# A change to a kernel

A Trainium2 kernel in raw Bass. Each change is traced through the code before it is run; then its result is given, and at the end why.

## The inputs

From the reference program:

~~~python
D_MODEL = 1024
BATCH = 1
SEQ = 512
DEPTH = 1
PLE_DIM = 256
RMS_EPS = 1e-6
RWKV_HEADS = 8
RWKV_HEAD_DIM = 64
RWKV_WIDTH = RWKV_HEADS * RWKV_HEAD_DIM
DECAY_LORA = 64
AAA_LORA = 64
GATE_LORA = 128
GN_EPS = 64e-5
RWKV_COLS = 3 * RWKV_WIDTH + DECAY_LORA + AAA_LORA + GATE_LORA
DIFF_HEADS = 4
DIFF_HEAD_DIM = 64
DIFF_QK_WIDTH = DIFF_HEADS * 2 * DIFF_HEAD_DIM
DIFF_V_DIM = 2 * DIFF_HEAD_DIM
DIFF_V_WIDTH = DIFF_HEADS * DIFF_V_DIM
DIFF_COLS = 2 * DIFF_QK_WIDTH + DIFF_V_WIDTH
ROPE_THETA = 10000.0
Q_BLOCK = 128
GATE_COLS = 2 * D_MODEL
IN_COLS = RWKV_COLS + DIFF_COLS + GATE_COLS
N_GROUPS = 4
EXPERTS_PER_GROUP = 8
N_EXPERTS = N_GROUPS * EXPERTS_PER_GROUP
TOP_K = 2
EXPERT_FF = 512
ROW_BLOCK = 128
DEPTH_2 = 2
GRID_W = 64
CTX_LEN = 256
EPS = 1e-6
N_MOD = 6
A_HEADS = 8
A_KV_HEADS = 2
A_GROUP = A_HEADS // A_KV_HEADS
A_HEAD_DIM = 64
A_WIDTH = A_HEADS * A_HEAD_DIM
A_KV_WIDTH = A_KV_HEADS * A_HEAD_DIM
A_SCALE = A_HEAD_DIM ** -0.5
B_GROUPS = 4
def setup_inputs(seed=0):
    out = dict(first_inputs(seed))
    for name, value in second_inputs(seed + 1).items():
        if name != "x":
            out[name + "_2"] = value
    return out
def setup_inputs(seed=0):
    import zlib
    import numpy as np
    out = dict(_drawn_inputs(seed))
    spreads = {}
    factors = {'rwkv_ln_b': 4.137,
     'lambda_k1': 2.88,
     'lambda_q2': 3.226,
     'lambda_k2': 4.467,
     'b_group': 3.788,
     'b_expert_router': 3.394,
     'norm_ple': 2.911,
     'norm_mix_g_2': 2.849,
     'a_q_gain_2': 8.0,
     'a_k_gain_2': 8.0,
     'pool_scale_2': 3.295,
     'na_rel_bias_2': 5.908,
     'moe_b_group_2': 36.584,
     'moe_b_expert_2': 28.186}
    for name, (base, spread) in spreads.items():
        noise = np.random.default_rng([zlib.crc32(name.encode()), seed]).standard_normal(out[name].shape)
        drawn = base * np.exp(spread * noise) if base else spread * noise
        out[name] = jnp.asarray(drawn.astype(out[name].dtype))
    for name, factor in factors.items():
        out[name] = (out[name] * factor).astype(out[name].dtype)
    return out
~~~

## The kernel

This version passes the check below. Parts that the changes do not touch are left out, as marked.

~~~python
import math
from contextlib import ExitStack
import numpy as np
import concourse.bass as bass
from concourse import mybir
ALU = mybir.AluOpType
ACT = mybir.ActivationFunctionType
AX = mybir.AxisListType
F32 = mybir.dt.float32
F32R = mybir.dt.float32r
I32 = mybir.dt.int32
U32 = mybir.dt.uint32
P = 128
D = 1024
KD = D // P
SEQ = 512
CTXL = 256
XT0 = CTXL // P
NT = SEQ // P
NTA = NT + XT0
# ... lines 21 to 28 left out
NE = 32
FF = 512
KF = FF // P
NG = 4
# ... lines 33 to 35 left out
HALF = P // 2
TOKS = 4
FIRST = {(NT, False): (17, 2), (NTA, True): (14, 4), (NT, True): (15, 3)}
# ... lines 39 to 59 left out
T_END = T_KEYP + 1
# ... lines 61 to 73 left out
        for step in range(NE):
# ... lines 75 to 80 left out
        for step in range(len(self.fixed), NE):
# ... lines 82 to 116 left out
    halves = 2 * (p % HALF) + p // HALF
# ... lines 118 to 151 left out
class Scope:
    used = []
# ... lines 154 to 166 left out
    def sb(self, name, shape, dt=F32):
        return self.stack.enter_context(self.nc.sbuf_tensor(f"{self.name}_{name}", shape, dt, side=self.side))
# ... lines 169 to 172 left out
    def sem(self, name):
        self.sems.append(self.nc.alloc_semaphore(f"{self.name}_{name}"))
        return self.sems[-1]
# ... lines 176 to 179 left out
        self.eng, self.sem, self.n = eng, sem, 0
# ... lines 181 to 193 left out
def bc_row(ap, n):
    return ap.rearrange("(a n) -> a n", a=1).to_broadcast([P, n])
def norm_phase(nc, name, xs, tab, gain, hT=None, htok=None, mods=None, ahead=None, columns=None, mix=None, out=None):
    n = len(xs)
    with Scope(nc, name) as s:
        kinds = []
# ... lines 200 to 206 left out
        which = [[k for k, m in enumerate(kinds) if m is mods[t]][0] for t in range(n)]
# ... lines 208 to 213 left out
        H = htok if htok is not None else s.sb("h", [P, n, D])
        sq = s.sb("sq", [P, D])
        ss = s.sb("ss", [P, 3, n])
        pt = [s.ps(f"pt{i}", 2) for i in range(2)]
        ssq_done, ms_done, root_done, h_done = (s.sem(k) for k in ("ssq", "ms", "root", "h"))
        t_done, evac_a, evac_v, v_own = (s.sem(k) for k in ("t", "eva", "evv", "vown"))
# ... lines 220 to 336 left out
        self.raw = [s.sb(f"{name}first{i}", [P, 1, 512]) for i in range(count)]
        self.raw_in = [s.sem(f"{name}first{i}") for i in range(count)]
# ... lines 339 to 351 left out
    index = {j: i for i, j in enumerate(jobs)}
# ... lines 353 to 363 left out
        first = ahead.raw if ahead else []
        raw = first + [s.sb(f"raw{i}", [P, 1, 512]) for i in range(RAW - len(first))]
        w = [s.pair(f"w{i}", [P, 1, 512]) for i in range(RING)]
        banks = [s.ps(f"acc{i}") for i in range(BANKS)]
        raw_in = (ahead.raw_in if ahead else []) + [s.sem(f"raw{i}") for i in range(RAW - len(first))]
        hi_done, lo_done, mm_done, own, pre_in = (s.sem(k) for k in ("hi", "lo", "mm", "own", "pre"))
# ... lines 370 to 447 left out
def linear(lhs, nk, tiles, W, cols, evac, on="v", behind=None):
    return dict(lhs=lhs, nk=nk, tiles=tiles, W=W, cols=cols, evac=evac, on=on, behind=behind)
def transpose_phase(nc, name, src, nt, nk, dst, tab, ahead=None):
    G = min(nk, 4)
# ... lines 452 to 454 left out
        t_done, hi_done, lo_done = s.sem("t"), s.sem("hi"), s.sem("lo")
# ... lines 456 to 484 left out
def heads_phase(nc, name, tab, items, T, pool=None, clear=None):
    with Scope(nc, name) as s:
# ... lines 487 to 495 left out
        loaded, sq_done, summed, ss_done, root_done, y_done, t_done, evac, evac_lo = (
            s.sem(k) for k in ("ld", "sq", "sum", "ss", "root", "y", "t", "evac", "evlo"))
        pair = isinstance(items[0]["dst"](items[0]["tiles"][0]), tuple)
        own = s.sem("own")
# ... lines 500 to 519 left out
        def _(v):
# ... lines 521 to 525 left out
                link(v.tensor_scalar(gains[i][:, :], gains[i][:, :], it["scale"], None, ALU.mult))
# ... lines 527 to 554 left out
            for j, (i, t) in enumerate(jobs):
# ... lines 556 to 563 left out
                root = st2[:, j, 0:h].rearrange("p (h e) -> p h e", e=2).unsqueeze(3).to_broadcast(full)
# ... lines 565 to 611 left out
def difference_phase(nc, name, tab, qT, kT, value, nlam, o, clear):
    jobs = [(h, t) for h in range(4) for t in range(NT)]
    nj = len(jobs)
    with Scope(nc, name) as s:
# ... lines 616 to 622 left out
        sm = s.sb("sum", [P, nj, 2])
        rs = s.sb("rsum", [P, nj, 2])
        share = s.sb("share", [P, nj])
        s_done, max_done, exp_done, mix_done, t_done, ev, pv_done, post_done, own = (
# ... lines 627 to 669 left out
        def _(act):
            for j in range(nj + 3):
                if j >= 3:
# ... lines 673 to 675 left out
                    act.activation(o[:, t, h * P:(h + 1) * P], psO[i % 2][:, 0:P], ACT.Copy,
                                   scale=rs[:, i, 0:1]).then_inc(post_done, 1)
# ... lines 678 to 714 left out
def attend_phase(nc, name, tab, slots, nk, start, prob, row, bias=None):
# ... lines 716 to 724 left out
    with Scope(nc, name) as s:
        psS = s.ps("score", 4)
        ring = [s.ps(f"turned{i}") for i in range(3)]
# ... lines 728 to 731 left out
        bs, on = row
        s_done = [s.sem(f"s{e}") for e in E]
        t_done, ev_done = ([s.sem(f"{k}{i}") for i in range(3)] for k in ("t", "ev"))
        max_done, exp_done, pv_done, rs_done, w_done, b_done, b_out, norm_done, oh_done, ol_done, own = (
# ... lines 736 to 789 left out
        def _(pe):
            def scores(p):
# ... lines 792 to 794 left out
                for n, (lo, width, key) in enumerate(sl["parts"]):
                    for z, (qz, kz) in enumerate(((0, 0), (0, 1), (1, 0))):
                        for e in E:
                            k = key(e)[kz]
                            to = psS[:, 1024 * e + lo:1024 * e + lo + width]
# ... lines 800 to 851 left out
        def _(act):
# ... lines 853 to 857 left out
            def exps(p, e):
# ... lines 859 to 865 left out
                act.activation(prob[2 * (p % 2) + e][:, 0:sl["n"]], psS[:, 1024 * e + start:1024 * e + start + sl["n"]], ACT.Exp,
                               scale=-1.0 if bias else 1.0, bias=nm[:, i:i + 1], accum_out=sm[:, i:i + 1]).then_inc(exp_done, 1)
# ... lines 868 to 905 left out
                v.tensor_tensor_reduce(near, near, sl["add"](inner[u % 2][e], edge[e]), 1.0, cm[:, i:i + 1], ALU.add, ALU.min,
                                       nm[:, i:i + 1]).then_inc(max_done, 1)
# ... lines 908 to 930 left out
def feature_phase(nc, name, hT, W, jobs, RAW=2, shift=None):
    RING, BANKS = 2, 4
    LATE = 2 if isinstance(jobs[0][3], tuple) else 1
    PARTS = 4
# ... lines 935 to 937 left out
    with Scope(nc, name) as s:
        raw = [s.sb(f"raw{i}", [P, KD, 256]) for i in range(RAW)]
        w = [s.pair(f"w{i}", [P, KD, 256]) for i in range(RING)]
        banks = [s.ps(f"acc{i}") for i in range(BANKS)]
        raw_in = [[s.sem(f"w{i}{j}") for j in range(PARTS)] for i in range(RAW)]
        hi_done, lo_done, mm_done, ev, ev_hi = (s.sem(k) for k in ("hi", "lo", "mm", "ev", "evh"))
        pair = isinstance(jobs[0][3], tuple)
# ... lines 945 to 1019 left out
                            v.tensor_scalar(keep[:, :], shift["rows"], -1.0, 1.0, ALU.mult, ALU.add).then_inc(kept, 1)
# ... lines 1021 to 1058 left out
def rwkv_prepare(nc, tab, rt, clear, pr, KR, BT, KDT, Vt, KDt, Bt, PC, bonus, gate):
# ... lines 1060 to 1063 left out
    with Scope(nc, "rr") as s:
# ... lines 1065 to 1071 left out
        low_done, lora_mm, lora_ev, sq_done, ss_mm, root_done, inv_done, wide_done, rn_done = (
# ... lines 1073 to 1075 left out
        t_done, t_ev, g_mm, g_ev, pc_done, v_own = (s.sem(k) for k in ("td", "te", "gm", "ge", "pc", "vo"))
# ... lines 1077 to 1079 left out
        def _(act):
# ... lines 1081 to 1091 left out
            def move(n):
# ... lines 1093 to 1095 left out
                act.activation(dst[:, :, i * P:(i + 1) * P], psT[n % 2][:, :].rearrange("p (t d) -> p t d", t=NT), ACT.Copy,
                               scale=(-1.0 if kind == "b" else 1.0)).then_inc(t_ev, 1)
# ... lines 1098 to 1225 left out
def rwkv_chunks(nc, tab, rtab, KR, BT, KDT, U):
    HALF = [slice(CH * q, CH * q + CH) for q in range(2)]
# ... lines 1228 to 1255 left out
    with Scope(nc, "ri") as s:
        G, BU, NB = 2, 8, 4
# ... lines 1258 to 1263 left out
        lt_done, m1, y_done, m2, x_done = ([s.sem(f"{k}{i}") for i in range(G)] for k in ("lt", "m1", "y", "m2", "x"))
# ... lines 1265 to 1269 left out
        def _(pool):
            for b, l in steps:
# ... lines 1272 to 1276 left out
                pool.tensor_tensor(LT[g][:, :, :], U[:, BU * b:BU * b + BU, 0, :], mask, ALU.mult).then_inc(lt_done[g], 1)
        @block.tensor
        def _(pe):
# ... lines 1280 to 1289 left out
            def first(b, l):
                g, n, _ = at(b, l)
                pe.wait_ge(lt_done[g], n + 1)
                pe.wait_ge(y_done[g], n)
                pe.wait_ge(x_done[g], n)
                for j in range(BU):
                    for r in HALF:
                        mm = pe.matmul(p1[g][r, j * CH:(j + 1) * CH], LT[g][r, j, :], X[g][r, 0, j, :], start=True, stop=True)
                mm.then_inc(m1[g], 1)
# ... lines 1299 to 1329 left out
        def _(v):
            eye = rtab[:, R_EYE:R_EYE + CH].unsqueeze(1).to_broadcast([P, BU, CH])
            for b, l in steps:
# ... lines 1333 to 1335 left out
                if l == 0:
                    v.wait_ge(lt_done[g], n + 1)
# ... lines 1338 to 1347 left out
def rwkv_scan(nc, tab, A, U, KR, Vt, KDt, Bt, PC, y, bonus, gate, GL, AG):
    HALF = [slice(CH * q, CH * q + CH) for q in range(2)]
    with Scope(nc, "rs") as s:
# ... lines 1351 to 1356 left out
        st_done, r_mm, r_ev, u_mm, u_ev, ys_mm, y_mm, y_ev, s_mm, own = (
            s.sem(k) for k in ("st", "rm", "re", "um", "ue", "ysm", "ym", "ye", "sm", "own"))
# ... lines 1359 to 1362 left out
        def _(sp):
            sp.dma_start(lw[:, :], bc_row(A["rwkv_ln_w"], RW)).then_inc(ld, 16)
            sp.dma_start(lb[:, :], bc_row(A["rwkv_ln_b"], RW)).then_inc(ld, 16)
# ... lines 1366 to 1461 left out
def rwkv_finish(nc, A, y, GL, AG, gate, nlam, lam_init):
    with Scope(nc, "rf") as s:
# ... lines 1464 to 1466 left out
        ld, dd, ee, cd, sd, ss, root, own = (s.sem(k) for k in ("ld", "dd", "ee", "cd", "sd", "ss", "root", "own"))
        block = s.block()
        @block.sync
        def _(sp):
            for i, n in enumerate(("lambda_q1", "lambda_k1", "lambda_q2", "lambda_k2")):
                sp.dma_start(r[:, i, :], bc_row(A[n], HD)).then_inc(ld, 16)
        @block.scalar
        def _(act):
# ... lines 1475 to 1477 left out
            act.wait_ge(ss, 1)
            act.activation(st[:, 2, :], st[:, 1, :], ACT.Sqrt).then_inc(root, 1)
# ... lines 1480 to 1482 left out
        def _(v):
            link = Chain(v, own)
# ... lines 1485 to 1488 left out
            for t, e in enumerate(every):
                v.tensor_reduce(st[:, 0, e], heads(y, t), AX.X, ALU.add).then_inc(own, 1)
            link.n += NT
            v.wait_ge(own, link.n)
# ... lines 1493 to 1495 left out
            for t, e in enumerate(every):
                v.wait_ge(sd, t + 1)
                v.tensor_reduce(st[:, 1, e], heads(sq, t), AX.X, ALU.add).then_inc(own, 1)
            link.n += NT
            v.wait_ge(own, link.n)
            v.tensor_scalar(st[:, 1, :], st[:, 1, :], 1.0 / HD, GN_EPS, ALU.mult, ALU.add).then_inc(ss, 1)
# ... lines 1502 to 1505 left out
            v.wait_ge(root, 1)
# ... lines 1507 to 1514 left out
def route_phase(nc, name, tab, xs, gain, mods, wg, bg, we, be, hbuf, stream, R, plan):
    n = len(xs)
    NL = 8 + NE
    with Scope(nc, name) as s:
        kinds = []
        for m in mods or [(gain, None)]:
            if not any(m is k for k in kinds):
                kinds.append(m)
# ... lines 1523 to 1535 stand in the diff
        gi, ei = s.sb("gi", [P, n, 8], U32), s.sb("ei", [P, n, 8], U32)
        gf = s.sb("gf", [P, n])
        pen = s.sb("pen", [P, n, NG])
        emk = s.sb("emk", [P, n, NG, EPG])
        ef = s.sb("ef", [P, 2, n])
        W = plan.n_pass
# ... lines 1542 to 1553 left out
        shift = s.sb("shift", [P, 1])
# ... lines 1555 to 1557 left out
        ge = s.sb("ge", [P, n, NG])
        gs, e2 = s.sb("gs", [P, n]), s.sb("e2", [P, n])
        big = s.sb("big", [P, NE, n])
        nb, inc_, dlt = (s.sb(k, [P, NE]) for k in ("nb", "inc", "dlt"))
        sf = s.sb("sf", [P, 2, n])
        of = s.sb("of", [P, MAXOV])
        pt = [s.ps(f"pt{i}", 2) for i in range(2)]
        psL = [s.ps(f"L{i}") for i in range(2)]
        LT = [s.sb(f"LT{i}", [P, P]) for i in range(2)]
        fold = s.sb("fold", [P, NL])
# ... lines 1568 to 1575 stand in the diff
        order_done, turn_mm, tid_done, src_done = (s.sem(k) for k in ("order", "turn", "tid", "src"))
        plan_tab, plan_in = s.sb("plan", [P, T_END]), s.sem("plan")
        ident = tab[:, C_IDENT:C_IDENT + P]
        io = tab[:, C_IO:C_IO + NE]
        block = s.block()
        @block.sync
# ... lines 1582 to 1605 stand in the diff
            for i in range(2):
                stream.gather(pool, i, hbuf, n, R)
        @block.tensor
        def _(pe):
            def logits(t):
                pe.wait_ge(evac, 2 * t + 2)
                if t >= 2:
                    pe.wait_ge(l_read, t - 1)
                for k in range(KD):
                    at_row = 64 * (k % 2)
                    mm = pe.matmul(psL[t % 2][at_row:at_row + NL, 0:P], wr[:, k, :], hT[t % 2][:, k, :], start=(k < 2),
                                   stop=(k >= KD - 2), skip_group_check=True)
                mm.then_inc(lt_done, 1)
            def by_token(t):
                if t == 0:
                    pe.wait_ge(fold_done, 1)
                pe.wait_ge(lt_out, 2 * t + 2)
                pe.matmul(psL[t % 2][:, P:P + NL], LT[t % 2][0:64 + NL, :], fold[0:64 + NL, :], start=True, stop=True
                          ).then_inc(lg, 1)
            for t in range(n):
# ... lines 1626 to 1638 stand in the diff
                    by_token(t - 2)
            logits(n - 1)
            by_token(n - 2)
            by_token(n - 1)
            pe.wait_ge(oh_done, 1)
            pe.matmul(psC[:, 0:(n + 1) * NE], tab[:, C_ONES:C_ONES + P], run[:, :, :], start=True, stop=False)
            pe.matmul(psC[:, 0:n * NE], tab[:, C_TRI:C_TRI + P], oh01[:, :, :], start=False, stop=True).then_inc(c_mm, 1)
# ... lines 1646 to 1658 left out
        def _(act):
            link = Chain(act, a_own)
            def square(t):
                if t:
                    act.wait_ge(ssq_done, t)
                act.activation(sq[:, :], xs[t], ACT.Square, accum_out=ss[:, 0, t:t + 1]).then_inc(ssq_done, 1)
            def turned(t):
                for half in range(2):
                    act.wait_ge(t_done, 2 * t + half + 1)
                    if t >= 2:
                        act.wait_ge(lt_done, t - 1)
                    act.activation(hT[t % 2][:, 4 * half:4 * half + 4, :],
                                   pt[t % 2][:, half * 512:(half + 1) * 512].rearrange("p (k t) -> p k t", k=4),
                                   ACT.Copy).then_inc(evac, 1)
            def small(t):
                act.wait_ge(lt_done, t + 1)
                if t == 0:
                    act.wait_ge(fold_done, 1)
                else:
                    act.wait_ge(lg, max(t - 1, 1))
                for half in range(2):
                    act.activation(LT[t % 2][64 * half:64 * half + NL, :], psL[t % 2][64 * half:64 * half + NL, 0:P], ACT.Copy
                                   ).then_inc(lt_out, 1)
            square(0)
            for t in range(n):
                act.wait_ge(ms_done, t + 1)
                act.activation(ss[:, 2, t:t + 1], ss[:, 1, t:t + 1], ACT.Sqrt).then_inc(root_done, 1)
# ... lines 1686 to 1699 left out
        def _(v):
            link = Chain(v, own)
            def mean(t):
                v.wait_ge(ssq_done, t + 1)
                v.tensor_scalar(ss[:, 1, t:t + 1], ss[:, 0, t:t + 1], 1.0 / D, EPS, ALU.mult, ALU.add).then_inc(ms_done, 1)
            def norm(t):
                i = which[t]
                v.wait_ge(root_done, t + 1)
                link(v.reciprocal(ss[:, 0, t:t + 1], ss[:, 2, t:t + 1]))
                v.wait_ge(rows_in[i], 32 if SH[i] is not None else 16)
                to = tok[t % TOKS]
# ... lines 1711 to 1721 stand in the diff
                v.tensor_tensor(L[:, t, :], psL[t % 2][:, P:P + NL], br[:, :], ALU.add).then_inc(l_read, 1)
                v.wait_ge(l_read, t + 1)
                link(v.max(gm[:, t, :], L[:, t, 0:8]))
                link(v.max_index(gi[:, t, :], gm[:, t, :], L[:, t, 0:8]))
            def choose(a, b):
                T = b - a
                link(v.tensor_copy(gf[:, a:b], gi[:, a:b, 0]))
                link(v.tensor_tensor(pen[:, a:b, :], io[:, 0:NG].unsqueeze(1).to_broadcast([P, T, NG]),
                                     gf[:, a:b].unsqueeze(2).to_broadcast([P, T, NG]), ALU.not_equal))
                link(v.tensor_scalar(pen[:, a:b, :], pen[:, a:b, :], NEG, None, ALU.mult))
                link(v.tensor_tensor(emk[:, a:b, :, :], L[:, a:b, 8:NL].rearrange("p t (g j) -> p t g j", j=EPG),
                                     pen[:, a:b, :].unsqueeze(3).to_broadcast([P, T, NG, EPG]), ALU.add))
# ... lines 1734 to 1741 left out
                for t in range(a, b):
                    ins = v.tensor_tensor(run[:, t + 1, :], run[:, t, :], oh01[:, t, :], ALU.add)
                    if t < n - 1:
                        link(ins)
                    else:
                        ins.then_inc(oh_done, 1)
            v.memset(wr[:, :, NG:8], 0.0).then_inc(padded, 1)
            v.memset(br[:, NG:8], NEG).then_inc(padded, 1)
            for z in LT:
                link(v.memset(z[:, :], 0.0))
            v.tensor_tensor(fold[:, :], tab[:, C_IDENT:C_IDENT + NL], tab[:, C_IDENT + 64:C_IDENT + 64 + NL], ALU.add
                            ).then_inc(fold_done, 1)
            link(v.memset(run[:, 0, :], 0.0))
            if plan.sorted:
                link(v.memset(turn[:, NE:NE + 1], float(NE)))
            mean(0)
            for t in range(n):
                if t + 1 < n:
# ... lines 1760 to 1766 stand in the diff
                group(t)
            choose(0, n - 2)
            group(n - 2)
            group(n - 1)
            choose(n - 2, n)
            v.tensor_tensor(ge[:, :, :], L[:, :, 0:NG], gm[:, :, 0:1].to_broadcast([P, n, NG]), ALU.subtract).then_inc(a_in, 1)
# ... lines 1773 to 1776 left out
            spread = lambda row: row.unsqueeze(1).to_broadcast([P, 2 * n, NE])
# ... lines 1778 to 1780 left out
            v.wait_ge(plan_in, 16)
            v.wait_ge(c_mm, 2 if plan.sorted else 1)
            cnt = psC[:, n * NE:(n + 1) * NE]
            if plan.sorted:
                link(v.scalar_tensor_tensor(out=key[0:NE, :], in0=cnt[0:NE, :], scalar=float(NE), in1=plan_tab[0:NE, T_KEYS:T_KEYS + NE],
                                            op0=ALU.mult, op1=ALU.add))
                link(v.scalar_tensor_tensor(out=mine[0:NE, :], in0=psI[0:NE, 192:193], scalar=float(NE),
                                            in1=plan_tab[0:NE, T_KEYP:T_KEYP + 1], op0=ALU.mult, op1=ALU.add))
# ... lines 1789 to 1791 left out
                v.tensor_scalar(order[0:NE, 0:NE], plan_tab[0:NE, T_RANK:T_RANK + NE], place[0:NE, 0:1],
# ... lines 1793 to 1799 left out
            if plan.sorted:
# ... lines 1801 to 1807 left out
                link(v.tensor_scalar(shift[:, :], top, -1.0, float(NE), ALU.mult, ALU.add))
                link(v.scalar_tensor_tensor(out=beyond[:, :, :], in0=pos[:, :, :], scalar=float(P), in1=beyond[:, :, :],
                                            op0=ALU.is_ge, op1=ALU.mult))
                v.scalar_tensor_tensor(out=late[:, :, :, 0], in0=beyond[:, :, :], scalar=float(-P), in1=pos[:, :, :],
                                       op0=ALU.mult, op1=ALU.add).then_inc(own, 1)
                v.scalar_tensor_tensor(out=spare[:, :, :], in0=beyond[:, :, :], scalar=float(-HALF), in1=spare[:, :, :],
                                       op0=ALU.mult, op1=ALU.add).then_inc(own, 1)
                v.scalar_tensor_tensor(out=pass_[:, :, :], in0=beyond[:, :, :], scalar=shift[:, 0:1], in1=ef[:, :, :],
                                       op0=ALU.mult, op1=ALU.add).then_inc(own, 1)
                link.n += 3
                v.wait_ge(own, link.n)
# ... lines 1819 to 1832 left out
            if plan.sorted:
                v.tensor_copy(stream.perm[:, :], turn[:, 0:NE]).then_inc(own, 1)
# ... lines 1835 to 1868 left out
            v.tensor_copy(R.slots[:, :, :], sf[:, :, :]).then_inc(own, 1)
            v.tensor_scalar(R.rel[:, :, :], sf[:, :, :], float(-W * P), None, ALU.add).then_inc(own, 1)
# ... lines 1871 to 1875 left out
            v.tensor_copy(R.ovid[:, :], of[:, :]).then_inc(own, 1)
            v.tensor_copy(R.nov[:, :], inc_[:, NE - 1:NE]).then_inc(own, 1)
# ... lines 1878 to 1892 left out
class Stream:
    PER = 6
    COLS = KD * FF // 2
    def __init__(self, s, w1, w3, w2, plan, table, first, more, onward):
        self.plan, self.table, self.n_first = plan, table, first
        self.xin = [s.sb(f"xin{i}", [P, D]) for i in range(2)]
        self.x_in = [s.sem(f"xin{i}") for i in range(2)]
        self.perm = s.sb("perm", [P, NE], I32)
        self.ring, self.onward = first + more, onward
        total = 6 * NE
        self.end = {slot: max(q for q in range(total) if q % self.ring == slot) for slot in range(self.ring)}
# ... lines 1904 to 1912 stand in the diff
        parts += [w2.rearrange("e (p k) n -> e p (k n)", p=P)[:, :, i * self.COLS:(i + 1) * self.COLS] for i in range(2)]
        self.src = parts
        self.pieces = []
        for step in range(NE + 1):
            if step < NE:
                self.pieces += [(step, 0), (step, 1)]
            if step:
                self.pieces += [(step - 1, 4), (step - 1, 5)]
            if step < NE:
                self.pieces += [(step, 2), (step, 3)]
# ... lines 1923 to 1925 left out
                self.uses += [(q, 0), (q, 1)]
            if q:
                self.uses += [(q - 1, 4), (q - 1, 5)]
            if q < plan.n_pass:
                self.uses += [(q, 2), (q, 3)]
        self.index = {use: q + 1 for q, use in enumerate(self.uses)}
        self.last = {step: q for q, (step, column) in enumerate(plan.order)}
# ... lines 1933 to 1944 stand in the diff
        rows = self.plan.width[column]
        pool.indirect_dma_start(out=self.xin[q % 2][0:rows, :], out_offset=None, in_=hbuf[0:n * P, :],
                                in_offset=bass.IndirectOffsetOnAxis(ap=R.src[0:rows, column:column + 1], axis=0),
                                bounds_check=n * P - 1, oob_is_err=False).then_inc(self.x_in[q % 2], 16)
    def freed(self, place):
        step, j = self.fetched[place]
        return self.index[self.last[step], j]
    def have(self, pe, q, j):
        q = self.place[self.plan.order[q][0], j]
        pe.wait_ge(self.raw_in[q % self.ring], 16 * (q // self.ring + 1))
        return self.raw[q % self.ring]
def experts_phase(nc, name, tab, stream, n, hbuf, ybuf, R):
    hb = hbuf.rearrange("(b p) d -> b p d", p=P)
    yb = ybuf.rearrange("(b p) d -> b p d", p=P)
    yh = ybuf.rearrange("r (h d) -> (r h) d", h=2)
    ident = tab[:, C_IDENT:C_IDENT + P]
    plan = stream.plan
    N = plan.n_pass
    wide = [plan.width[column] == P for step, column in plan.order]
    UP = 3
    at_bank = [sum(2 if w else 1 for w in wide[:s]) for s in range(N)]
# ... lines 1966 to 1972 stand in the diff
        y = [s.sb(f"y{i}", [P, D]) for i in range(2)]
        pu = [s.ps(f"up{i}") for i in range(UP)]
        ph, px, py = s.ps("hT"), s.ps("xT", 2), s.ps("y", 2)
        at = [s.sb(f"at{i}", [P, P]) for i in range(2)]
        used, xt_done, x_out, sig_done, h_done, ht_done, ht_out, y_done = (
            s.sem(k) for k in ("used", "xt", "xo", "sig", "h", "ht", "hto", "yd"))
        y_out = [s.sem(f"yo{i}") for i in range(2)]
        ov_free, ov_half, ov_at, ov_used, ov_x, ov_up, ov_sig, ov_h, ov_turn, ov_ht, ov_mm, ov_y, moved = (
            s.sem(f"ov{k}") for k in ("free", "half", "at", "used", "x", "up", "sig", "h", "turn", "ht", "mm", "y", "moved"))
        ov_tile = [s.sem(f"ovtile{i}") for i in range(2)]
        ov_in = [s.sem(f"ovin{i}") for i in range(stream.PER)]
        ov_raw = [raw[slot] for slot in stream.spare]
        flag, ov_over = s.sb("flag", [P, 1]), s.sem("ovover")
# ... lines 1986 to 1995 stand in the diff
                    e = sp.value_load(stream.perm[0:1, step:step + 1], min_val=0, max_val=NE - 1)
                    src = stream.src[j][bass.ds(e, 1), :, :].rearrange("e p n -> p (e n)")
                sp.dma_start(raw[q % stream.ring][:, :], src).then_inc(stream.raw_in[q % stream.ring], 16)
            for slot in stream.row_slots:
                sp.wait_ge(used, stream.freed(stream.end[slot]))
            stream.onward.load_rows(sp)
            nov = sp.value_load(R.nov[0:1, 0:1], min_val=0, max_val=MAXOV)
            with sp.If(nov > 0):
                with sp.Fori(0, nov) as j:
                    e = sp.value_load(R.ovid[0:1, bass.ds(j, 1)], min_val=0, max_val=NE - 1)
                    sp.wait_ge(ov_free, sp.snap(16 * j + 16))
                    for t in range(n):
                        if t >= 2:
                            sp.wait_ge(ov_used, sp.snap(n * j + t - 1))
                        sp.dma_start(xin[t % 2][:, :], hb[t]).then_inc(ov_tile[t % 2], 16)
                        if t == 1:
                            for i in range(stream.PER):
                                src = stream.src[i][bass.ds(e, 1), :, :].rearrange("e p n -> p (e n)")
                                sp.dma_start(ov_raw[i][:, :], src).then_inc(ov_in[i], 16)
        @block.gpsimd
        def _(pool):
# ... lines 2017 to 2026 left out
            for q in range(N):
                if q + 2 < N:
                    pool.wait_ge(xt_done, q + 1)
                    stream.gather(pool, q + 2, hbuf, n, R)
# ... lines 2031 to 2034 left out
            for t in range(stream.onward.DEEP):
                stream.onward.gather(pool, t)
        @block.tensor
        def _(pe):
            def turn_x(q):
# ... lines 2040 to 2043 left out
                cols = xin[q % 2][0:rows, :].rearrange("t (p k) -> t k p", k=KD)
                for k in range(KD):
                    mm = pe.transpose(px[:, k * rows:(k + 1) * rows], cols[:, k, :], tab[0:rows, C_IDENT:C_IDENT + rows])
                mm.then_inc(xt_done, 1)
            def turn_h(q):
                pe.wait_ge(h_done, q + 1)
                rows = P if wide[q] else HALF
                cols = h[0:rows, :].rearrange("t (p k) -> t k p", k=KF)
# ... lines 2052 to 2054 left out
            def up(q, half, ks):
                x = xT[q % 2]
                if wide[q]:
                    for z in range(2):
# ... lines 2059 to 2064 left out
                        if k == 3:
                            mm.then_inc(used, 1)
                else:
                    w = [stream.have(pe, q, 2 * half + z) for z in range(2)]
                    out = pu[banks_of[q][0]]
                    for k in ks:
                        kk = 4 * half + k
                        for z in range(2):
# ... lines 2073 to 2075 left out
                            if k == 3:
                                mm.then_inc(used, 1)
            def down(q):
# ... lines 2079 to 2081 left out
                for j in range(2):
# ... lines 2083 to 2092 left out
                    mm.then_inc(used, 1)
            turn_x(0)
            for q in range(N + 1):
                if q < N:
                    pe.wait_ge(x_out, q + 1)
                    if free_after[q]:
                        pe.wait_ge(h_done, free_after[q])
# ... lines 2100 to 2117 left out
            with pe.If(nov > 0):
                with pe.Fori(0, nov) as j:
                    for t in range(n):
                        pe.wait_ge(ov_tile[t % 2], 8 * n * j + 16 * (t // 2 + 1))
                        pe.wait_ge(ov_at, n * j + t + 1)
                        cols = xin[t % 2][:, :].rearrange("t (p k) -> t k p", k=KD)
# ... lines 2124 to 2137 left out
                    cols = h[:, :].rearrange("t (p k) -> t k p", k=KF)
# ... lines 2139 to 2152 left out
        def _(act):
            def take_x(q):
                act.wait_ge(xt_done, q + 1)
                cols = KD * (P if wide[q] else HALF)
                act.activation(xT[q % 2][:, 0:cols], px[:, 0:cols], ACT.Copy).then_inc(x_out, 1)
            def gate(q):
                act.wait_ge(used, stream.index[q, 2])
                if q:
                    act.wait_ge(h_done, q)
# ... lines 2162 to 2172 left out
            with act.If(nov > 0):
                with act.Fori(0, nov) as j:
# ... lines 2175 to 2179 left out
                    act.activation(hT[:, :], ph[:, :], ACT.Copy).then_inc(ov_ht, 1)
# ... lines 2181 to 2188 left out
        def _(v):
            def take_h(q):
                v.wait_ge(ht_done, q + 1)
                cols = KF * (P if wide[q] else HALF)
                v.tensor_copy(hT[:, 0:cols], ph[:, 0:cols]).then_inc(ht_out, 1)
            def take_y(q):
                v.wait_ge(used, stream.index[q, 5])
                if q >= 2:
                    v.wait_ge(y_out[q % 2], 16 * (q // 2))
                cols = D if wide[q] else D // 2
                v.tensor_copy(y[q % 2][:, 0:cols], py[:, 0:cols]).then_inc(y_done, 1)
            def product(q):
                v.wait_ge(sig_done, q + 1)
                v.wait_ge(used, stream.index[q, 3])
# ... lines 2203 to 2205 left out
                v.tensor_tensor(h[0:rows, :], sg[0:rows, :], pu[banks_of[q][-1]][0:rows, :], ALU.mult).then_inc(h_done, 1)
# ... lines 2207 to 2233 left out
def moe(nc, name, tab, R, xs, gain, mods, wg, bg, we, be, w1, w3, w2, hbuf, ybuf, plan, table, onward):
    first, more = FIRST[len(xs), plan.sorted]
    with Scope(nc, name) as o:
        stream = Stream(o, w1, w3, w2, plan, table, first, more, onward)
        route_phase(nc, name + "r", tab, xs, gain, mods, wg, bg, we, be, hbuf, stream, R, plan)
        experts_phase(nc, name + "e", tab, stream, len(xs), hbuf, ybuf, R)
class Combine:
    DEEP = 3
    def __init__(self, nc, name, R, ybuf, mods, gates=None):
        self.R, self.ybuf, self.mods, self.gates = R, ybuf, mods, gates
        self.rows, self.kinds = [], []
# ... lines 2245 to 2251 left out
        many = len(self.rows) + sum(1 if sh is None else 2 for sc, sh in self.kinds)
# ... lines 2253 to 2255 left out
        self.SC, self.SH = [], []
        for sc, sh in self.kinds:
# ... lines 2258 to 2261 left out
        self.rows_in = [s.sem(f"rows{i}") for i in range(len(self.kinds))]
# ... lines 2263 to 2267 left out
        self.xs = xs
        self.first = [s.sb(f"first{i}", [P, D]) for i in range(2)]
        self.first_done, self.used = s.sem("first"), s.sem("used")
    def load_rows(self, sp):
        for i, (sc, sh) in enumerate(self.kinds):
# ... lines 2273 to 2304 left out
class Modulation:
    COLS = 2048
# ... lines 2307 to 2309 left out
    def side(self, s, groups, ring, first=False):
# ... lines 2311 to 2313 left out
        self.m, self.groups, self.ring, self.with_c = m, groups, ring, first
# ... lines 2315 to 2317 left out
        self.row = self.bias
# ... lines 2319 to 2322 left out
        self.c_in, self.b_in, self.silu, self.mm_done, self.row_done, self.one_done, self.gain_done, self.stored = (
            s.sem(f"ada{k}") for k in ("c", "b", "silu", "mm", "row", "one", "gain", "out"))
# ... lines 2325 to 2428 left out
class PoolSide:
# ... lines 2430 to 2433 left out
        self.w, self.sc = s.sb("poolw", [P, 4, P]), s.sb("poolsc", [P, 4])
# ... lines 2435 to 2467 left out
    def scalar(self, act, j):
# ... lines 2469 to 2475 left out
        if 0 <= j - 2 < len(self.units):
            g, k = self.units[j - 2]
            act.wait_ge(self.m2, j - 1)
            act.activation(self.parts[k]["dst"][0][:, g, :], self.ps2[k][:, 0:self.parts[k]["nt"] * P], ACT.Copy,
                           scale=self.sc[:, g:g + 1]).then_inc(self.hi, 1)
# ... lines 2481 to 2497 left out
def subln_phase(nc, tab, o, w, factor):
    n = NT * 4
    with Scope(nc, "sub") as s:
# ... lines 2501 to 2503 left out
        ld, ms, rt, own = (s.sem(k) for k in ("ld", "ms", "rt", "own"))
# ... lines 2505 to 2536 left out
def first_mixer(nc, tab, A, xs, dram, modulation):
    with Scope(nc, "m1", clear=True) as m:
# ... lines 2539 to 2542 left out
        hT = m.pair("hT", [P, KD, SEQ])
        norm_phase(nc, "n1", xs, tab, A["norm_mix"], hT=hT)
        win = A["w_in"]
        with Scope(nc, "m2") as f:
# ... lines 2547 to 2552 left out
            with Scope(nc, "m3") as q:
                pr = q.sb("pr", [P, 14, SEQ])
                rt = RwkvTables(q, A, rtab)
                feature_phase(nc, "rp", hT, win[:, 0:1792], [(m, 0, SEQ, pr[:, m, :], 1.0) for m in range(14)], RAW=1,
                              shift=dict(load=rt.load, came=rt.par_in, loads=96, rows=rt.par[:, 0:14], mu=rt.col))
# ... lines 2558 to 2567 left out
        with Scope(nc, "m5") as q:
# ... lines 2569 to 2581 left out
            heads_phase(nc, "h1", tab, [
                dict(src=part(0), heads=8, tiles=range(NT), gain=A["q_norm"], rope=lambda t: t, rope_src=rope, axes=1,
                     scale=0.125, dst=turned(qT)),
                dict(src=part(512), heads=8, tiles=range(NT), gain=A["k_norm"], rope=lambda t: t, rope_src=None, axes=1,
                     scale=1.0, dst=turned(kT))], SEQ, clear=clear)
# ... lines 2587 to 2610 left out
def ple(nc, tab, A, xs, modulation, mix):
    allt = lambda c: range(NT)
    with Scope(nc, "pl") as m:
        hT = m.pair("hT", [P, KD, SEQ])
# ... lines 2615 to 2643 left out
    for rows, n in ((range(XT0, NTA), NTA * P), (range(XT0), CTXL)):
# ... lines 2645 to 2657 left out
def even_mixer(nc, tab, A, xs, mod, modulation):
    is_x = lambda t: 0 if t >= XT0 else 1
    with Scope(nc, "e1", clear=True) as m:
        pj = m.sb("pj", [P, NTA, 1280])
        with Scope(nc, "e3") as r:
            hT = r.pair("hT", [P, KD, NTA * P])
# ... lines 2664 to 2673 left out
        with Scope(nc, "e2") as q:
            qT, kT = q.pair("qT", [P, 4, NTA * P]), q.pair("kT", [P, 2, NTA * P])
            with Scope(nc, "e4") as w:
# ... lines 2677 to 2684 left out
                heads_phase(nc, "he", tab, [
# ... lines 2686 to 2691 left out
                    dict(src=keys, heads=4, tiles=rc, gain=A["a_k_gain_2"], rope=None, rope_src=None,
                         scale=1.0, dst=turned(kT), **common)], NTA * P,
                    pool=lambda s: PoolSide(s, [A["band_x"], A["band_c"]], A["pool_w_2"], A["pool_scale_2"], pooled))
            attend_phase(nc, "ae", tab, even_pairs(qT, kT, lambda k, kv: pj[:, k, 640 + HD * kv:704 + HD * kv], oT), nk=(NTA, NTA),
                         start=0, prob=[q.sb(f"prob{i}", [P, NTA * P])[:, :] for i in range(4)],
                         row=[pj[:, i, 0:256] for i in range(2)])
        G = [m.sb(f"G{j}", [P, D]) for j in range(2)]
# ... lines 2699 to 2701 left out
def odd_pairs(qT, kT, vv):
    near = [(0, 1), (0, 1, 2), (1, 2, 3), (2, 3)]
    slots = []
    for m in range(8):
        for t in (0, 1, 3, 2):
            n = P * len(near[t])
            first = CTXL + P * near[t][0]
# ... lines 2709 to 2727 left out
def odd_mixer(nc, tab, A, xs, ctx, mod, relpad, mix):
    is_x = lambda t: 0 if t >= XT0 else 1
    with Scope(nc, "o2") as q:
        hT = q.pair("hT", [P, KD, NTA * P])
# ... lines 2732 to 2739 left out
        with Scope(nc, "o4") as w:
# ... lines 2741 to 2745 left out
                def rows(r):
                    base = relpad[h * 15 + 7 - r:h * 15 + 8 - r, :]
                    return bass.AP(tensor=base.tensor, offset=base.offset + HD - 17, ap=[[P - 1, 16], [16 * P, 8], [1, WIN]])
# ... lines 2749 to 2756 left out
            attend_phase(nc, "ao", tab, odd_pairs(qT, kT, vv), nk=(4, 5), start=256,
                         bias=dict(load=load, loads=8, mask=mask, parts=(5, 2), inner=384, edge=512, home=home),
                         prob=[w.sb(f"prob{i}", [P, 512])[:, :] for i in range(2)] + [ctx[:, i, 0:640] for i in range(2)],
                         row=[w.sb(k, [P, 256])[:, :] for k in ("brow", "on")])
        G = [q.sb("G0", [P, D])]
# ... lines 2762 to 2764 left out
def fused_blocks(nc, A, out, upto=None):
    Scope.used = []
    hbuf = nc.dram_tensor("hbuf", [NTA * P, D], F32, kind="Internal").ap()
# ... lines 2768 to 2770 left out
    with nc.allow_non_contiguous_dma("parameter vectors, once"), Scope(nc, "g") as g:
# ... lines 2772 to 2802 left out
        xs = [ctx[:, t, :] for t in range(XT0)] + xq
        load_phase(nc, "lc", [(ctx[:, :, :], A["ctx_2"].rearrange("(t p) d -> p t d", p=P))])
        for l in range(2):
# ... lines 2806 to 2809 left out
            pair = [(mod(j, 4), mod(j, 3)) for j in range(2)]
# ... lines 2811 to 2876 left out
~~~

## The check

Each version is built for the chip and then run in the instruction-level simulator with its race detector on. The run must end, and the outputs must be finite and agree with the reference within bounds. A version can fail by a data race, a semaphore race, a deadlock, NaN or inf, wrong values, a read of memory that it has not written, or a refusal by the build. The simulator fills memory that was never written with NaN and refuses most reads of bytes that still belong to an earlier tile.

## Change 1, to the kernel above

~~~diff
--- before.py
+++ after.py
@@ -1523,13 +1523,21 @@
         if not mods:
             mods = [kinds[0]] * n
         which = [[k for k, m in enumerate(kinds) if m is mods[t]][0] for t in range(n)]
-        SC = [s.sb(f"scale{i}", [P, D]) for i in range(len(kinds))]
-        SH = [s.sb(f"shift{i}", [P, D]) if k[1] is not None else None for i, k in enumerate(kinds)]
+        halves = [[h[:, i * D:(i + 1) * D] for i in range(2)] for h in stream.lend()]
+        tok = [h[:, :] for h in stream.xin] + halves.pop(0)
+        rows_home = [h for pair in halves for h in pair]
+        many = sum(1 if k[1] is None else 2 for k in kinds)
+        rows_home += [s.sb(f"row{i}", [P, D])[:, :] for i in range(len(rows_home), many)]
+        SC, SH = [], []
+        for k in kinds:
+            SC.append(rows_home.pop(0))
+            SH.append(rows_home.pop(0) if k[1] is not None else None)
+        own_hT = [h.rearrange("p (k t) -> p k t", t=P) for h in rows_home[:2]]
+        hT = own_hT + [s.sb(f"hT{i}", [P, KD, P])[:, :, :] for i in range(len(own_hT), 2)]
         sq = s.sb("sq", [P, D])
         ss = s.sb("ss", [P, 3, n])
-        tok = stream.xin + [s.sb(f"tok{i}", [P, D]) for i in range(2, min(n, TOKS))]
-        hT = [s.sb(f"hT{i}", [P, KD, P]) for i in range(2)]
         wr = s.sb("wr", [P, KD, NL])
+        wgc, wec = s.sb("wgc", [P, KD, NG]), s.sb("wec", [P, KD, NE])
         br = s.sb("br", [P, NL])
         L = s.sb("L", [P, n, NL])
         gm, em = s.sb("gm", [P, n, 8]), s.sb("em", [P, n, 8])
@@ -1568,8 +1576,8 @@
         psC, psI = s.ps("C"), s.ps("I")
         rows_in = [s.sem(f"rows{i}") for i in range(len(kinds))]
         stored = [s.sem(f"stored{i}") for i in range(TOKS)]
-        wr_in, padded, ssq_done, ms_done, root_done, h_done, lt_done, lt_out, fold_done = (
-            s.sem(k) for k in ("wr", "padded", "ssq", "ms", "root", "h", "lt", "lto", "fold"))
+        wr_in, br_in, wr_done, padded, ssq_done, ms_done, root_done, h_done, lt_done, lt_out, fold_done = (
+            s.sem(k) for k in ("wr", "br", "wrd", "padded", "ssq", "ms", "root", "h", "lt", "lto", "fold"))
         t_done, evac, lg, l_read, oh_done, c_mm, at_done, i_mm = (
             s.sem(k) for k in ("t", "ev", "lg", "lr", "oh", "cm", "at", "im"))
         a_in, a_out, own, a_own = (s.sem(k) for k in ("ai", "ao", "own", "aown"))
@@ -1582,24 +1590,35 @@
         def _(sp):
             def rows(i):
                 sc, sh = kinds[i]
-                sp.dma_start(SC[i][:, :], bc_row(sc, D)).then_inc(rows_in[i], 16)
+                sp.dma_start(SC[i], bc_row(sc, D)).then_inc(rows_in[i], 16)
                 if sh is not None:
-                    sp.dma_start(SH[i][:, :], bc_row(sh, D)).then_inc(rows_in[i], 16)
+                    sp.dma_start(SH[i], bc_row(sh, D)).then_inc(rows_in[i], 16)
             rows(0)
-            sp.wait_ge(padded, 2)
-            sp.dma_start(wr[:, :, 0:NG], wg.rearrange("(p k) n -> p k n", p=P)).then_inc(wr_in, 16)
-            sp.dma_start(wr[:, :, 8:NL], we.rearrange("(p k) n -> p k n", p=P)).then_inc(wr_in, 16)
-            sp.dma_start(br[:, 0:NG], bc_row(bg, NG)).then_inc(wr_in, 16)
-            sp.dma_start(br[:, 8:NL], bc_row(be, NE)).then_inc(wr_in, 16)
-            sp.dma_start(plan_tab[:, :], stream.table).then_inc(plan_in, 16)
+            sp.dma_start(wgc[:, :, :], wg.rearrange("(p k) n -> p k n", p=P)).then_inc(wr_in, 16)
+            sp.dma_start(wec[:, :, :], we.rearrange("(p k) n -> p k n", p=P)).then_inc(wr_in, 16)
             for i in range(1, len(kinds)):
                 rows(i)
-            stream.first(sp)
+            stream.first(sp, 0, 2)
+            sp.wait_ge(padded, 2)
+            sp.dma_start(br[:, 0:NG], bc_row(bg, NG)).then_inc(br_in, 16)
+            sp.dma_start(br[:, 8:NL], bc_row(be, NE)).then_inc(br_in, 16)
+            sp.dma_start(plan_tab[:, :], stream.table).then_inc(plan_in, 16)
+            stream.first(sp, 2, stream.n_first)
+            for t in range(2, min(n, TOKS)):
+                sp.wait_ge(stored[t], 16)
+                sp.wait_ge(t_done, 2 * t + 2)
+            stream.first(sp, stream.n_first, stream.n_first + 1)
+            sp.wait_ge(h_done, n)
+            sp.wait_ge(lt_done, n)
+            stream.first(sp, stream.n_first + 1, stream.ring)
         @block.gpsimd
         def _(pool):
+            pool.wait_ge(wr_in, 32)
+            pool.tensor_copy(wr[:, :, 0:NG], wgc[:, :, :]).then_inc(wr_done, 1)
+            pool.tensor_copy(wr[:, :, 8:NL], wec[:, :, :]).then_inc(wr_done, 1)
             for t in range(n):
                 pool.wait_ge(h_done, t + 1)
-                pool.dma_start(hbuf[t * P:(t + 1) * P, :], tok[t % TOKS][:, :]).then_inc(stored[t % TOKS], 16)
+                pool.dma_start(hbuf[t * P:(t + 1) * P, :], tok[t % TOKS]).then_inc(stored[t % TOKS], 16)
             for i, z in enumerate(stored):
                 pool.wait_ge(z, 16 * ((n - 1 - i) // TOKS + 1))
             pool.wait_ge(src_done, 1)
@@ -1626,13 +1645,14 @@
                 pe.wait_ge(h_done, t + 1)
                 if t >= 2:
                     pe.wait_ge(evac, 2 * t - 2)
-                cols = tok[t % TOKS][:, :].rearrange("t (p k) -> t k p", k=KD)
+                cols = tok[t % TOKS].rearrange("t (p k) -> t k p", k=KD)
                 for k in range(KD):
                     mm = pe.transpose(pt[t % 2][:, k * P:(k + 1) * P], cols[:, k, :], ident)
                     if k % 4 == 3:
                         mm.then_inc(t_done, 1)
                 if t == 0:
-                    pe.wait_ge(wr_in, 64)
+                    pe.wait_ge(padded, 2)
+                    pe.wait_ge(wr_done, 2)
                 else:
                     logits(t - 1)
                 if t >= 2:
@@ -1711,11 +1731,10 @@
                 if t >= TOKS:
                     v.wait_ge(stored[t % TOKS], 16 * (t // TOKS))
                     v.wait_ge(t_done, 2 * (t - TOKS) + 2)
-                ins = v.scalar_tensor_tensor(out=to[:, :], in0=xs[t], scalar=ss[:, 0, t:t + 1], in1=SC[i][:, :],
-                                             op0=ALU.mult, op1=ALU.mult)
+                ins = v.scalar_tensor_tensor(out=to, in0=xs[t], scalar=ss[:, 0, t:t + 1], in1=SC[i], op0=ALU.mult, op1=ALU.mult)
                 if SH[i] is not None:
                     link(ins)
-                    ins = v.tensor_tensor(to[:, :], to[:, :], SH[i][:, :], ALU.add)
+                    ins = v.tensor_tensor(to, to, SH[i], ALU.add)
                 ins.then_inc(h_done, 1)
             def group(t):
                 v.wait_ge(lg, t + 1)
@@ -1760,7 +1779,7 @@
                     mean(t + 1)
                 norm(t)
                 if t == 1:
-                    v.wait_ge(wr_in, 64)
+                    v.wait_ge(br_in, 32)
                 if t >= 3:
                     group(t - 3)
             for t in range(max(n - 3, 0), n - 2):
@@ -1904,9 +1923,9 @@
         by_end = sorted(range(first), key=lambda slot: self.end[slot])
         lent = onward.row_tiles + onward.y_tiles
         self.row_slots, self.lent = by_end[:len(onward.row_tiles)], by_end[:len(lent)]
-        own = iter([s.sb(f"raw{i}", [P, self.COLS]) for i in range(first - len(lent))])
-        self.raw = [lent[self.lent.index(slot)] if slot in self.lent else next(own) for slot in range(first)]
-        self.raw_in = [s.sem(f"raw{i}") for i in range(first)]
+        own = iter([s.sb(f"raw{i}", [P, self.COLS]) for i in range(self.ring - len(lent))])
+        self.raw = [lent[self.lent.index(slot)] if slot in self.lent else next(own) for slot in range(self.ring)]
+        self.raw_in = [s.sem(f"raw{i}") for i in range(self.ring)]
         self.spare = [slot for slot in range(first) if slot not in self.lent][:self.PER]
         parts = [w.rearrange("e (p k) n -> e p (k n)", p=P)[:, :, i * self.COLS:(i + 1) * self.COLS]
                  for i in range(2) for w in (w1, w3)]
@@ -1933,12 +1952,11 @@
         known = [p for p in self.pieces if p[0] < len(plan.fixed)]
         self.fetched = known + [p for p in self.pieces if p[0] >= len(plan.fixed)]
         self.place = {piece: q for q, piece in enumerate(self.fetched)}
-    def grow(self, s):
-        more = range(self.n_first, self.ring)
-        self.raw += [s.sb(f"raw{i}", [P, self.COLS]) for i in more]
-        self.raw_in += [s.sem(f"raw{i}") for i in more]
-    def first(self, sp):
-        for q, (step, j) in enumerate(self.fetched[:self.n_first]):
+    def lend(self):
+        return [self.raw[slot] for slot in range(self.n_first, self.ring)]
+    def first(self, sp, a, b):
+        for q in range(a, b):
+            step, j = self.fetched[q]
             sp.dma_start(self.raw[q][:, :], self.src[j][self.plan.fixed[step]]).then_inc(self.raw_in[q], 16)
     def gather(self, pool, q, hbuf, n, R):
         step, column = self.plan.order[q]
@@ -1966,7 +1984,6 @@
     banks_of = [[(at_bank[s] + i) % UP for i in range(2 if wide[s] else 1)] for s in range(N)]
     free_after = [max([r for r in range(s) if set(banks_of[r]) & set(banks_of[s])], default=-1) + 1 for s in range(N)]
     with Scope(nc, name) as s:
-        stream.grow(s)
         raw, xin, x_in = stream.raw, stream.xin, stream.x_in
         xT = [s.sb(f"xT{i}", [P, D]) for i in range(2)]
         hT, sg, h = s.sb("hT", [P, FF]), s.sb("sig", [P, FF]), s.sb("h", [P, FF])
@@ -1986,10 +2003,9 @@
         block = s.block()
         @block.sync
         def _(sp):
-            for q in range(stream.n_first, len(stream.fetched)):
+            for q in range(stream.ring, len(stream.fetched)):
                 step, j = stream.fetched[q]
-                if q >= stream.ring:
-                    sp.wait_ge(used, stream.freed(q - stream.ring))
+                sp.wait_ge(used, stream.freed(q - stream.ring))
                 if step < len(plan.fixed):
                     src = stream.src[j][plan.fixed[step]]
                 else:
~~~

### Trace

1. The diff, in order.
   - Route setup: `SC`, `SH`, `tok[2..3]` and part of `hT` move into halves of the raw slots from `lend()`. `wgc`, `wec` are new.
   - Semaphores `br_in`, `wr_done` are new.
   - Sync queue: router weights go to `wgc`/`wec`, `br` has its own semaphore, and `first` is split into four ranges, two of them behind waits.
   - Pool: two copies into `wr`; the stores use AP tiles.
   - Tensor: `cols` from an AP; waits on `padded` and `wr_done`.
   - Vector: AP operands; `br_in` 32 replaces `wr_in` 64.
   - Stream: all `ring` raw tiles and semaphores are made at once; `grow` goes, `lend` comes.
   - Experts: the sync loop starts at `stream.ring`.

2. Tile counts. `FIRST` gives (first, more) of (17,2), (14,4), (15,3), so rings are 19, 18, 18. A raw tile is `[P, COLS]`, COLS = 8*512/2 = 2048, and each half is `[P, 1024]`. `halves.pop(0)` gives `tok[2]`, `tok[3]`; 2, 6 or 4 halves remain.
   - One kind without shift, more=2: `SC` takes one, `own_hT` one, and the second `hT` is made by `s.sb`.
   - Two kinds with shifts, more=4: four rows, two halves left for `hT`.
   - more=3: with two rows, two halves serve `hT`; with four rows none is left and both `hT` are made.

   After the pops, `rows_home` can hold only halves, each used once. No two names share a half.

3. Shapes. `h.rearrange("p (k t) -> p k t", t=P)` on 1024 columns is `[P, 8, 128]`, the old `hT` shape. `tok[t % TOKS].rearrange("t (p k) -> t k p", k=KD)` splits 1024 columns into 8 by 128. Partitions stay in dim 0 with a whole row step, which the Trainium skill's page on SBUF requires. All starts are multiples of 4 bytes. Legal.

4. Space. Route gains more*8 KiB and loses 8 KiB of `tok`, 4 KiB per row and 8 KiB of `hT`. For more=2: 16 - 8 - 4 - 8 + 4 (one `hT` still made) = 0. For more=4: 32 - 8 - 16 - 8 = 0. For more=3 with two rows: 24 - 8 - 8 - 8 = 0; with four rows: 24 - 8 - 16 - 8 + 8 = 0. What is left is `wgc` (8*4*4 = 128 bytes) and `wec` (8*32*4 = 1024 bytes), 1152 bytes. The expert phase keeps its total. The whole total cannot be formed, because many allocations are left out; a small risk stays open.

5. Do the early loads index `plan.fixed` out of range? `first` now covers q up to ring-1 with no branch on `perm`. The known pieces number 6*len(fixed), and the old code already loaded 14 or 15 of them by `self.plan.fixed[step]`. That needs at least 3 fixed steps, as 12 < 14, hence 18 known pieces. Sorted rings are exactly 18. The unsorted ring of 19 needs 4 fixed steps; the old 17 proves only 3. The unsorted plan issues its passes without `perm` being written (`if plan.sorted: v.tensor_copy(stream.perm...)`), so the old expert loop could work only if every step was fixed. Closed.

6. Overwrite of `tok[2]`, `tok[3]` in slot `n_first`. Before `stream.first(sp, stream.n_first, stream.n_first + 1)`, sync waits for t=2: `stored[2] >= 16`, `t_done >= 6`; for t=3: `stored[3] >= 16`, `t_done >= 8`. Each transpose group increments `t_done` twice. With n=4 these are the last users. With n=6, t=4 uses `tok[0]` and t=5 `tok[1]`, so slots 2 and 3 serve one token each. The store is one DMA per semaphore and 16 is its full count. Vector's writes precede `h_done`, on which both readers waited. Closed.

7. Overwrite of `SC`, `SH`, `hT` in the later slots. The waits are `h_done >= n` and `lt_done >= n`. The last norm increments `h_done` on the instruction that reads `SH`, or `SC` if there is no shift; with a shift, the multiply went through `link` first. `lt_done` rises on each token's last matmul, and matmuls complete in order, so n counts every read of `hT`. ScalarE's writes to `hT` precede through `pe.wait_ge(evac, 2 * t + 2)`. No later use of these names stands in the printed route code. Closed.

8. Can sync's waits form a cycle? Everything the others need is issued first: rows(0), `wgc`, `wec`, the other rows, then `br` and `plan_tab` after `padded` 2. Vector raises `padded` by its first two memsets. Pool waits `wr_in` 32, copies, then stores. Tensor needs `padded` 2 and `wr_done` 2 at t=0. With n=6, `norm(4)` waits `stored[0] >= 16` and `t_done >= 2`, neither depending on the blocked loads. `logits(n-1)` needs `evac` 2n and `l_read` n-2, which ScalarE and Vector supply. No printed wait of the route phase names a late raw load. No cycle.

9. Who writes `wr` before its first read? Columns 0:4 and 8:40 come from Pool, 4:8 from Vector's memset. Tensor waits for both before `logits(0)`. The Pool copies and the memset are now unordered: could they be counted as overlapping? Their bytes are disjoint, though interleaved over k. In the passing code the two DMAs into `wr[:, :, 0:NG]` and `wr[:, :, 8:NL]` were likewise unordered and interleaved, so the detector separates such strides. Pool reads `wgc` and `wec` after 32, the full count of two DMAs, and waits for nothing smaller. Both operands are SBUF, legal for GpSimd. The second copy does not read the first's output.

10. `br`: sync writes columns 0:4 and 8:40 after `padded` 2. Vector waits `br_in` 32 at t=1, before `group(0)` at t=3. Its own memset of 4:8 is ordered through `padded`, then sync, then `br_in`. Closed.

11. Semaphore counts. Every early load adds 16 to `raw_in[q]`, and `have` waits 16*(q//ring+1) = 16 for q < ring. The expert loop starts at q=ring and waits `stream.freed(q - stream.ring)`, the same wait as before. `self.end` is defined over `range(self.ring)`, and the lent slots lie below `first`; `own` has ring - len(lent) tiles for exactly that many slots. `spare` is unchanged. Raw tiles and semaphores belong to the outer scope, so a load in flight at the end of the route phase stays on live memory, and `have` awaits it.

12. Gathers into `xin` are still behind the final `stored` waits and `src_done`; `tok[0]` and `tok[1]` are still the same tiles, so nothing changes there.

13. Weighing. No ordering fault was found. The riskiest access is the weight load over `hT` and the scale rows, closed by `sp.wait_ge(h_done, n)` and `sp.wait_ge(lt_done, n)`. The open item is the 1152-byte growth in the route phase. The forecast is a pass.

Verdict before the run: it passes the check (chance of passing: 84 in 100).

### Result

The version passed the check. It also gave the right result on a Trainium2 chip.

## Why change 1 passed

A near version failed with a semaphore race:

~~~text
SemaphoreRace: Pool (I-6803) waits for semaphore $142 f1r_wr >= 32, which can be met by SP (I-6769) (incremented it to 16), SP (I-6770) (incremented it to 32) and also by SP (I-6774) (incremented it to 48), SP (I-6775) (incremented it to 64): on hardware the wait may pass after either.
~~~

From that version to this one:

~~~diff
--- before.py
+++ after.py
@@ -1577,6 +1577,6 @@
         rows_in = [s.sem(f"rows{i}") for i in range(len(kinds))]
         stored = [s.sem(f"stored{i}") for i in range(TOKS)]
-        wr_in, wr_done, padded, ssq_done, ms_done, root_done, h_done, lt_done, lt_out, fold_done = (
-            s.sem(k) for k in ("wr", "wrd", "padded", "ssq", "ms", "root", "h", "lt", "lto", "fold"))
+        wr_in, br_in, wr_done, padded, ssq_done, ms_done, root_done, h_done, lt_done, lt_out, fold_done = (
+            s.sem(k) for k in ("wr", "br", "wrd", "padded", "ssq", "ms", "root", "h", "lt", "lto", "fold"))
         t_done, evac, lg, l_read, oh_done, c_mm, at_done, i_mm = (
             s.sem(k) for k in ("t", "ev", "lg", "lr", "oh", "cm", "at", "im"))
@@ -1601,6 +1601,6 @@
             stream.first(sp, 0, 2)
             sp.wait_ge(padded, 2)
-            sp.dma_start(br[:, 0:NG], bc_row(bg, NG)).then_inc(wr_in, 16)
-            sp.dma_start(br[:, 8:NL], bc_row(be, NE)).then_inc(wr_in, 16)
+            sp.dma_start(br[:, 0:NG], bc_row(bg, NG)).then_inc(br_in, 16)
+            sp.dma_start(br[:, 8:NL], bc_row(be, NE)).then_inc(br_in, 16)
             sp.dma_start(plan_tab[:, :], stream.table).then_inc(plan_in, 16)
             stream.first(sp, 2, stream.n_first)
@@ -1780,5 +1780,5 @@
                 norm(t)
                 if t == 1:
-                    v.wait_ge(wr_in, 64)
+                    v.wait_ge(br_in, 32)
                 if t >= 3:
                     group(t - 3)
~~~

The easiest break was in the router loads. Pool now waits in the middle of the stream, `pool.wait_ge(wr_in, 32)`, before it copies `wgc` and `wec` into `wr`. That wait counts two DMAs, the loads of `wgc` and `wec`, and any other DMA that feeds the semaphore must be ordered after the wait or after those two loads. Here no other DMA feeds it; the two `br` loads raise `br_in`, which Vector awaits with `v.wait_ge(br_in, 32)`.

The near version sent all four to `wr_in`. The message says the wait for 32 can be met by I-6769 and I-6770, and also by I-6774 and I-6775, which raise it to 48 and 64; the only other loads on `wr_in` in that version are the two `br` loads. The only wait on the `br` side of sync is `sp.wait_ge(padded, 2)`, raised by Vector memsets that have nothing to do with the weight loads. The Trainium skill's page on DMA says that DMAs sharing a semaphore in flight can fill each other's count, since each engine posts its own +1. Pool could then copy `wgc` or `wec` before it had landed.

Before the change the shared semaphore was sound, because both users waited for 64, the sum of all four loads.

The reused slots hold too: `stored[t]` and `t_done` guard `tok[2]` and `tok[3]`, `h_done` and `lt_done` at n guard the rows and `hT`, before sync loads weights over them.

The trace in hindsight. The forecast was right. Step 9 decided the place of the near fault: it counts two DMAs for the full 32 and sees that Pool "waits for nothing smaller"; step 10 treats `br_in` alone. Neither says that a shared semaphore would break the wait, which is the reason for the split. Steps 6 and 7 close the reuse of the slots. Step 1 miscounts: three of the four `first` ranges stand behind waits, since `stream.first(sp, 2, stream.n_first)` also follows `sp.wait_ge(padded, 2)`; nothing in the verdict rests on it. Step 4 could not form the total; the build settles the 1152 bytes. Step 5 inferred from the old sorted branch that all unsorted steps are fixed, with the plan's lines left out, and step 9 took the tolerance of interleaved strides from the passing code; the pass settles both for the build and the simulator.

To carry over. When a wait for the sum of all DMAs on a semaphore is replaced by an earlier wait for some of them, check that every other DMA that raises the same semaphore is ordered after that wait or after the increments it counts; otherwise give each awaited group its own.
